# A change to a kernel

A Trainium2 kernel in Tile. Each change is traced through the code before it is run; then its result is given, and at the end why.

## The inputs

From the reference program:

~~~python
D_MODEL = 1024
BATCH = 1
SEQ = 512
DEPTH = 2
CHUNK = 64
N_META = 16
Q_BLOCK = 128
ROPE_THETA = 500000.0
NORM_EPS = 1e-6
POOL_WINDOWS = (2, 4, 8, 16)
POOL_GROUP = D_MODEL // 8
POOL_WIDTH = POOL_GROUP * len(POOL_WINDOWS)
DA_HEADS = 4
DA_DIM = 64
DA_VDIM = 2 * DA_DIM
DA_QK = DA_HEADS * 2 * DA_DIM
DA_WIDTH = DA_HEADS * DA_VDIM
DA_ROPE = DA_DIM // 4
DA_SUBLN_EPS = 1e-5
RW_HEAD = 64
RW_WIDTH = D_MODEL // 2
RW_HEADS = RW_WIDTH // RW_HEAD
RW_DECAY_LORA = 64
RW_A_LORA = 64
RW_GATE_LORA = 128
RW_SHIFT_WIDTH = 3 * RW_WIDTH + RW_DECAY_LORA + RW_A_LORA + RW_GATE_LORA
RW_SPLITS = (RW_WIDTH, 2 * RW_WIDTH, 3 * RW_WIDTH, 3 * RW_WIDTH + RW_DECAY_LORA,
             3 * RW_WIDTH + RW_DECAY_LORA + RW_A_LORA)
RW_GN_EPS = 64e-5
N_BRANCH = 3
BRANCH_WIDTH = 512
IN_PARTS = (POOL_WIDTH, DA_QK, DA_QK, DA_WIDTH, RW_SHIFT_WIDTH, N_BRANCH * D_MODEL)
IN_WIDTH = sum(IN_PARTS)
IN_SPLITS = tuple(int(s) for s in np.cumsum(IN_PARTS)[:-1])
D_FF = 2816
~~~

The reference program's inputs, by name, type and shape:

~~~text
x: float32 [1, 512, 1024]
meta_tokens: float32 [16, 1024]
norm_mix: float32 [2, 1024]
norm_ffn: float32 [2, 1024]
norm_final: float32 [1024]
w_in: float32 [2, 1024, 6912]
pool_w: float32 [2, 4, 128, 128]
pool_scale: float32 [2, 512]
da_lambda: float32 [2, 4, 64]
da_subln: float32 [2, 128]
rw_mu: float32 [2, 1792]
rw_w0: float32 [2, 512]
rw_w2: float32 [2, 64, 512]
rw_a0: float32 [2, 512]
rw_a2: float32 [2, 64, 512]
rw_g2: float32 [2, 128, 512]
rw_k_k: float32 [2, 512]
rw_k_a: float32 [2, 512]
rw_r_k: float32 [2, 8, 64]
rw_lnx_w: float32 [2, 512]
rw_lnx_b: float32 [2, 512]
w_branch: float32 [2, 3, 512, 1024]
w_out: float32 [2, 1024, 1024]
ffn_up: float32 [2, 1024, 5632]
ffn_conv: float32 [2, 3, 5632]
ffn_down: float32 [2, 2816, 1024]
~~~

## The kernel

This version passes the check below. Parts that the changes do not touch are left out, as marked.

~~~python
import math
from contextlib import ExitStack
import numpy as np
import concourse.bass as bass
import concourse.tile as tile
from concourse import mybir
from concourse._compat import with_exitstack
F32 = mybir.dt.float32
F32R = mybir.dt.float32r
AF = mybir.ActivationFunctionType
ALU = mybir.AluOpType
AX = mybir.AxisListType
PSUM = bass.MemoryType.PSUM
DRAM = bass.MemoryType.DRAM
D = 1024
KT = 8
L = 528
META = 16
DEPTH = 2
FF = 22
CH = 64
NCH = 9
PAD = 48
LP = L + PAD
NEG = -3.0e38
WINDOWS = (2, 4, 8, 16)
V_NM, V_NF, V_MU, V_W0, V_A0, V_KK, V_KA, V_RK = 0, 8, 16, 30, 34, 38, 42, 46
V_LNW, V_LNB, V_PSC, V_SUB, V_CONV = 50, 54, 58, 62, 63
NV = 63 + 132
T_POOL, T_Q, T_K, T_V, T_R, T_RK, T_RV, T_LORA, T_GL, T_GATE = 0, 4, 8, 12, 16, 20, 24, 28, 29, 30
class Build:
    def __init__(self, ctx, tc, ins, out, st):
# ... lines 33 to 36 left out
        self.const = ctx.enter_context(tc.tile_pool(name="const", bufs=1))
        self.wp = ctx.enter_context(tc.tile_pool(name="wp", bufs=2))
        self.xp = ctx.enter_context(tc.tile_pool(name="xp", bufs=8))
        self.pg = ctx.enter_context(tc.tile_pool(name="pg", bufs=1, space=PSUM))
# ... lines 41 to 43 left out
        self.dr = ctx.enter_context(tc.tile_pool(name="dr", bufs=1, space=DRAM))
        self.sp = st.enter_context(tc.tile_pool(name="start", bufs=1, side="right"))
        self.xin = self.sp.tile([128, KT, L], F32, name="xin")
        self.vecs = [self.load("vec", NV, None, ins["vec"][0])]
        self.warm = self.const.tile([128, 1], F32, name="warm")
        nc.gpsimd.memset(self.warm, 0.0)
        nc.scalar.copy(self.warm, self.warm)
        self.ready = []
        for k in range(0, KT, 2):
            nc.sync.dma_start(self.xin[:, k:k + 2], ins["xT"][:, k:k + 2])
            if k < 4:
                self.ready.append(self.raw_weights(ins["w_in"][0, T_Q][:, k * 256:k * 256 + 512], 512))
        c = self.load("consts", 7 * 128 + 64)
        self.ident, self.ones, self.blk, self.cen, self.spread, self.mask = (
            c[:, i * 128:(i + 1) * 128] for i in range(6))
        self.eye2 = c[:, 768:832]
        self.sums, self.means = c[:, 896:928], c[:, 928:960]
        self.vecs.append(self.const.tile([128, NV], F32, name="vec_b"))
        nc.sync.dma_start(self.vecs[1], ins["vec"][1])
        self.eps = {}
        for v in (1e-6, 1e-5, 64e-5):
            t = self.const.tile([128, 1], F32, name=f"eps{len(self.eps)}")
            nc.gpsimd.memset(t, v)
            self.eps[v] = t
    def nm(self, s):
        self.n += 1
        return f"{s}_{self.n}"
    def load(self, name, w, pool=None, src=None, eng=None):
        t = (pool or self.const).tile([128, w], F32, tag=f"ld_{name}", name=self.nm(name))
        (eng or self.nc.sync).dma_start(t, self.ins[name] if src is None else src)
        return t
    def psum(self, st, two=1, single=2):
        self.psc = st.enter_context(self.tc.tile_pool(name=self.nm("psc"), bufs=1, space=PSUM, reuse_waits="tile"))
        self.nss, self.ncc = two, single
    def psg(self, lane=None):
        if lane is None:
            self.flip ^= 1
            lane = "gf"[self.flip]
        if lane == "s":
            return self.pss()
        return self.pg.tile([128, 2, 512], F32, tag=lane, name=self.nm(lane))
    def pss(self):
        return self.psc.tile([128, 2, 512], F32, tag="s", name=self.nm("s"), bufs=self.nss)
    def pc(self):
        return self.psc.tile([128, 512], F32, tag="c", name=self.nm("c"), bufs=self.ncc)
    def pn(self):
        return self.psc.tile([128, 512], F32, tag="n", name=self.nm("n"))
    def wtile(self, kind, dt, cols, pool):
        nb = FILLBUFS if pool else MAINBUFS
        if pool is not None and pool is self.wide:
            nb = WIDEBUFS
        tag = ("raw", "whi", "wlo")[kind]
        return (pool or self.wp).tile([128, 512], dt, tag=tag, name=self.nm(tag), bufs=nb[kind])[:, :cols]
    def raw_weights(self, src, cols, pool=None):
        raw = self.wtile(0, F32, cols, pool)
        self.nc.sync.dma_start(raw, src)
        return raw
    def weights(self, src, cols, pool=None):
        nc = self.nc
        raw = self.ready.pop(0) if self.ready else self.raw_weights(src, cols, pool)
        hi, lo = self.wtile(1, F32R, cols, pool), self.wtile(2, F32R, cols, pool)
        nc.scalar.copy(hi, raw)
        nc.vector.tensor_tensor(lo, raw, hi.bitcast(F32), ALU.subtract)
        return hi, lo
    def gemm(self, src, xh, xl, c0, n, lane=None, pool=None):
        nc = self.nc
        nk = len(xh)
        ps = self.psg(lane)
        nh = n // 2
        for k0 in range(0, nk, 4):
            kn = min(4, nk - k0)
            hi, lo = self.weights(src[:, k0 * 128:(k0 + kn) * 128], kn * 128, pool)
            for k in range(kn):
                ks = slice(k * 128, k * 128 + 128)
                for j, (w, x) in enumerate(((hi, xh), (hi, xl), (lo, xh))):
                    for h in range(2):
# ... lines 120 to 123 left out
    @staticmethod
    def v2(ap):
        return ap.rearrange("p (h n) -> p h n", h=2)
    def fmm(self, ps, lhsT, rhs, n):
        nh = n // 2
        for h in range(2):
            self.nc.tensor.matmul(ps[:, h, :nh], lhsT, rhs[:, h * nh:(h + 1) * nh], start=True, stop=True)
        return ps[:, :, :nh]
    def stat_add(self, acc, x, k, tmp):
        nc = self.nc
        if k == 0:
            nc.scalar.activation(acc, x, AF.Square)
        else:
            sq = tmp()
            nc.scalar.activation(sq, x, AF.Square)
            nc.vector.tensor_tensor(acc, acc, sq, ALU.add)
    def split(self, hi, lo, src, scale):
        nc = self.nc
        nc.scalar.activation(hi, src, AF.Copy, scale=scale)
        nc.vector.scalar_tensor_tensor(lo, src, scale, hi.bitcast(F32), ALU.mult, ALU.subtract)
    def rstd_of(self, acc):
        nc = self.nc
        w, m = L // 6, 6
        ps = self.pss()
        for i in range(m):
            nc.tensor.matmul(ps[:w, 0, i:i + 1], acc[:, i * w:(i + 1) * w], self.ones[:, :1], start=True, stop=True)
        r = self.xp.tile([128, m], F32, tag="rsmall", name=self.nm("rsmall"), bufs=1)[:w]
        nc.scalar.activation(r, ps[:w, 0, :m], AF.Sqrt, bias=self.eps[1e-6][:w])
        nc.vector.reciprocal(r, r)
        dg = acc[:w].rearrange("p (a b) -> p a b", a=m)
        nc.vector.tensor_tensor(dg, self.ident[:w, :w].unsqueeze(1).broadcast_to([w, m, w]),
                                r.unsqueeze(2).broadcast_to([w, m, w]), ALU.mult)
        ps = self.fmm(self.pss(), self.ones[:w], acc[:w], L)
        rstd = self.xp.tile([128, L], F32, tag="rstd", name=self.nm("rstd"), bufs=1)
        nc.scalar.activation(self.v2(rstd), ps, AF.Copy, scale=float(D))
        return rstd
    def rsqrt_neg2(self, v, r):
        nc = self.nc
        nc.scalar.activation(r, v, AF.Sqrt)
        nc.vector.reciprocal(r, r)
        nc.vector.tensor_tensor(v, v, r, ALU.mult)
        nc.vector.tensor_tensor(v, v, r, ALU.mult)
        nc.vector.scalar_tensor_tensor(v, v, -3.0, r, ALU.add, ALU.mult)
    def xtile(self, tag):
        return self.xp.tile([128, L], F32R, tag=tag, name=self.nm(tag))
def attention_phase(B, l, vec, xh, xl, rstd, merged_dram, xsrc, c0, n):
    nc, tc = B.nc, B.tc
    li = 0.8 - 0.6 * math.exp(-0.3 * l)
    with ExitStack() as st:
        ap = st.enter_context(tc.tile_pool(name=f"att{l}", bufs=1, reuse_waits="tile"))
        B.psum(st)
        def T(tag, bufs=1, shape=(128, L), dt=F32):
            return ap.tile(list(shape), dt, tag=tag, name=B.nm(tag), bufs=bufs)
        ropec = B.load("rope_c", L, ap)
        ropes = B.load("rope_s", L, ap)
        lamv = B.load("lam", 256, ap, B.ins["lam"][l])
        ptab = B.load("pool_tab", 64, ap)
        poolw = B.load("pool_w", 512, ap, B.ins["pool_w"][l])
        pr = T("lam_pr", shape=(128, 2, 64))
        lv = lamv.rearrange("p (a b c) -> p a b c", a=2, b=2)
        nc.vector.tensor_tensor(pr, lv[:, :, 0, :], lv[:, :, 1, :], ALU.mult)
        ls = T("lam_s", shape=(128, 2))
        nc.vector.tensor_reduce(ls, pr, AX.X, ALU.add)
        nc.scalar.activation(ls, ls, AF.Exp)
        nlam = T("nlam", shape=(128, 1))
        nc.vector.tensor_tensor(nlam, ls[:, 1:2], ls[:, 0:1], ALU.subtract)
        nc.vector.tensor_scalar(nlam, nlam, -li, None, ALU.add)
        sub = T("sub", shape=(128, 1))
        nc.vector.tensor_scalar(sub, vec[:, V_SUB:V_SUB + 1], 1.0 - li, None, ALU.mult)
        B.wide = ap
        bh = [[T(f"bh{i}", 4, dt=F32R) for _ in range(4)] for i in range(2)]
# ... lines 195 to 198 left out
        def rope(tidx, lane="g"):
            ps = B.gemm(B.ins["w_in"][l, tidx], xh, xl, 0, L, lane)
            raw = T("qraw", 2)
            nc.scalar.copy(B.v2(raw), ps)
            q = T("q" if tidx < T_K else "k", 2)
            nc.vector.tensor_tensor(B.v2(q), ps, B.v2(ropec), ALU.mult)
            sh = T("qsh", 2)
            nc.vector.stream_shuffle(sh, raw, perm)
            nc.vector.tensor_tensor(sh, sh, ropes, ALU.mult)
            nc.vector.tensor_tensor(q, q, sh, ALU.add)
            return q
        def softmax_tile(h, q, k, vt, vm, o, ss, j):
# ... lines 211 to 319 left out
        def pool_linear(g, pooled):
            ps = B.fmm(B.psg("f"), poolw[:, g * 128:(g + 1) * 128], pooled, L)
            B.split(B.v2(bh[0][g]), B.v2(bl[0][g]), ps, vec[:, V_PSC + g:V_PSC + g + 1])
# ... lines 323 to 345 left out
KAP = 0.5 * math.exp(-0.5)
def rwkv_phase(B, l, vec, xh, xl, merged_dram, xsrc, xdst, c0, n):
    nc, tc = B.nc, B.tc
    ident = B.ident
    nh = n // 2
    with ExitStack() as st:
        rp = st.enter_context(tc.tile_pool(name=f"rw{l}", bufs=1, reuse_waits="tile"))
        sp = ExitStack()
        B.psum(sp, 2)
        sub = sp.enter_context(tc.tile_pool(name=f"rwp{l}", bufs=1, reuse_waits="tile"))
        def H():
            return sub.tile([128, 1184], F32, tag="h", name=B.nm("h"), bufs=HEAP)
        def H2(w):
            t = H()
            return t[:, :w], t[:, 592:592 + w]
        def T(tag, shape, bufs=1, dt=F32):
            return rp.tile(list(shape), dt, tag=tag, name=B.nm(tag), bufs=bufs)
# ... lines 363 to 375 left out
        def mixed(tidx, out, tmp):
            ps = B.gemm(B.ins["w_in"][l, tidx], xh, xl, 0, L, MIXLANE)
            i = tidx - T_R
            nc.gpsimd.memset(out[:, :PAD], 0.0)
            nc.gpsimd.memset(tmp[:, :1], 0.0)
            mu = vec[:, V_MU + i:V_MU + i + 1]
            nc.scalar.activation(B.v2(tmp[:, 1:1 + L]), ps, AF.Copy, scale=mu)
            nc.vector.scalar_tensor_tensor(B.v2(out[:, PAD:]), ps, omu[:, i:i + 1], B.v2(tmp[:, :L]),
                                           ALU.mult, ALU.add)
        lam = T("lamc", (128, NCH, 4))
        vy = T("vy", (128, 4, LP))
        Q = [T("q", (128, NCH, 2, 2, CH), 4) for _ in range(4)]
        GB = [T("gb", (128, NCH, 2, CH), 8) for _ in range(4)]
        BKT = [T("gb", (128, NCH, 2, CH), 8) for _ in range(4)]
        D1 = B.dr.tile([128, 1024], F32, tag=f"d1{l}", name=f"d1_{l}")
        D1c = B.dr.tile([8, 256], F32, tag=f"d1c{l}", name=f"d1c_{l}")
        D2 = B.dr.tile([128, 1024], F32, tag=f"d2{l}", name=f"d2_{l}")
        D3 = B.dr.tile([64, 1024], F32, tag=f"d3{l}", name=f"d3_{l}")
        D2c = B.dr.tile([8, 256], F32, tag=f"d2c{l}", name=f"d2c_{l}")
        bon = [B.dr.tile([128, 2, L], F32, tag=f"bon{l}{p}", name=f"bon_{l}_{p}") for p in range(4)]
        thd = [B.dr.tile([128, 2, L], F32, tag=f"thd{l}{p}", name=f"thd_{l}_{p}") for p in range(KT)]
        c3 = lambda ap: ap.rearrange("p (c t) -> p c t", c=NCH)
        def flat2(t):
            f = t.rearrange("p c e k -> p (c e k)")
            return f[:, :LP], f[:, LP:]
        vcol = lambda o, p: vec[:, o + p:o + p + 1]
        def decays(p):
            ps = B.pss()
            for h in range(2):
                nc.tensor.matmul(ps[:, h, :288], w2a2[0:64, p * 128:(p + 1) * 128],
                                 lora[0:64, h * 288:(h + 1) * 288], start=True, stop=True)
            ld, cs = H2(LP)
            nc.scalar.activation(B.v2(ld), ps[:, :, :288], AF.Tanh, scale=0.5, bias=w0h[:, p:p + 1])
            nc.scalar.activation(ld, ld, AF.Identity, scale=-KAP, bias=mkap)
            nc.vector.tensor_tensor_scan(cs, smask, ld, 0.0, ALU.mult, ALU.add)
            e2, sq = H2(NCH * 65)
            e2, sq = e2.rearrange("p (c t) -> p c t", c=NCH), sq[:, :LP]
            nc.gpsimd.memset(e2[:, :, 0:1], 1.0)
            nc.scalar.activation(e2[:, :, 1:], c3(cs), AF.Exp)
            e3 = cs
            nc.scalar.activation(e3, cs, AF.Exp, scale=-1.0)
            nc.gpsimd.tensor_copy(lam[:, :, p:p + 1], e2[:, :, 64:65])
            ps = B.pss()
            for h in range(2):
                nc.tensor.matmul(ps[:, h, :288], w2a2[64:128, p * 128:(p + 1) * 128],
                                 lora[64:128, h * 288:(h + 1) * 288], start=True, stop=True)
            tha = ld
            nc.scalar.activation(B.v2(tha), ps[:, :, :288], AF.Tanh, scale=0.5, bias=a0h[:, p:p + 1])
            return e2, e3, tha, sq
        def keys(p):
            k, kb, sq = flat2(GB[p])[0], *flat2(BKT[p])
            mixed(T_RK + p, k, kb)
            nc.scalar.activation(sq, k, AF.Square, scale=vcol(V_KK, p))
            rows = slice(32 * p, 32 * p + 32)
            for h in range(2):
                nc.tensor.matmul(kk2[rows, h, :288], B.sums, sq[:, h * 288:(h + 1) * 288], start=True, stop=True)
        def inputs(p):
            kb, tmp = flat2(BKT[p])
            mixed(T_R + p, flat2(GB[p])[1], tmp)
            mixed(T_RV + p, vy[:, p, :], kb)
        def operands(p, e2, e3, tha, sq):
            k, r = flat2(GB[p])
            kb = flat2(BKT[p])[0]
            rows = slice(32 * p, 32 * p + 32)
            ps = B.fmm(B.pss(), B.spread[rows], kkr[rows], LP)
            kkn = sq
            nc.vector.scalar_tensor_tensor(B.v2(kkn), B.v2(k), kkh[:, p:p + 1], ps, ALU.mult, ALU.mult)
            q = Q[p]
            bk = sub.tile([128, NCH, 3, CH], F32, tag="bk", name=B.nm("bk"), bufs=BKB)
            nc.vector.scalar_tensor_tensor(q[:, :, 0, 0, :], c3(kkn), -2.0, e2[:, :, 0:64], ALU.mult, ALU.mult)
            nc.vector.tensor_tensor(q[:, :, 0, 1, :], c3(r), e2[:, :, 1:65], ALU.mult)
            nc.scalar.copy(q[64:128, :, 1], q[64:128, :, 0])
            nc.vector.scalar_tensor_tensor(kb, tha, 1.0, kkn, ALU.add, ALU.mult)
            nc.scalar.activation(tha, tha, AF.Identity, scale=kah[:, p:p + 1], bias=oka[:, p:p + 1])
            kp = tha
            nc.vector.tensor_tensor(kp, k, tha, ALU.mult)
            nc.vector.tensor_tensor(bk[:, :, 1, :], c3(kb), c3(e3), ALU.mult)
            nc.vector.tensor_tensor(bk[:, :, 2, :], c3(kp), c3(e3), ALU.mult)
            nc.scalar.copy(bk[64:128, :, 0, :], bk[64:128, :, 2, :])
            nc.vector.scalar_tensor_tensor(kp, kp, vcol(V_RK, p), r, ALU.mult, ALU.mult)
            ps = B.fmm(B.pss(), B.blk, kp[:, PAD:], L)
            bo = sq[:, :L]
            nc.vector.tensor_tensor(B.v2(bo), ps, B.v2(vy[:, p, PAD:]), ALU.mult)
            nc.sync.dma_start(bon[p][:, 0], bo)
            return bk
        def products(p, bk):
            q, gb = Q[p], GB[p]
            for g in range(3):
                ps = B.pss()
                for eo in range(2):
                    s = slice(64 * eo, 64 * eo + 64)
                    for i in range(3):
                        c = 3 * g + i
                        nc.tensor.matmul(ps[:, eo, i * 128:(i + 1) * 128],
                                         bk[s, c, 1 - eo:3 - eo].rearrange("p a b -> p (a b)"),
                                         q[s, c, eo].rearrange("p a b -> p (a b)"), start=True, stop=True)
                for eo in range(2):
                    s = slice(64 * eo, 64 * eo + 64)
                    t = slice(64 - 64 * eo, 128 - 64 * eo)
                    view = ps[:, eo, :384].rearrange("p (c t) -> p c t", c=3)
                    mk = B.mask.unsqueeze(1).broadcast_to([128, 3, 128])
                    cc = slice(3 * g, 3 * g + 3)
                    nc.scalar.copy(gb[s, cc, 0], view[s, :, :64])
                    nc.vector.tensor_tensor(gb[s, cc, 1], view[s, :, 64:], mk[s, :, 64:], ALU.mult)
# ... lines 480 to 486 left out
                dst = D1c[p * 2 + eo:p * 2 + eo + 1].rearrange("a (s t) -> (a s) t", s=16)
                nc.sync.dma_start(dst, gb[64 * eo + 48:64 * eo + 64, 0, 0, 48:64])
            for a, b in ((0, 5), (5, 9)):
                ps = B.pss()
                for eo in range(2):
                    s = slice(64 * eo, 64 * eo + 64)
                    for c in range(a, b):
                        nc.tensor.transpose(ps[:, eo, (c - a) * 64:(c - a + 1) * 64],
                                            bk[s, c, 1 - eo:3 - eo].rearrange("p a b -> p (a b)"), ident[s, s])
                nc.scalar.copy(BKT[p][:, a:b].rearrange("p c e k -> p e c k"),
                               ps[:, :, :(b - a) * 64].rearrange("p e (c k) -> p e c k", k=64))
        lora, gl = H2(LP)
        kk2 = B.pss()
        kkr, bk, dec, gts = None, {}, {}, {}
        for c, p in ((t[0], int(t[1:])) for t in ORDER.split()):
            if c == "l":
                t0 = H()[:, :LP]
                if p:
                    mixed(T_GL, gl, t0)
                    nc.scalar.activation(gl, gl, AF.Tanh, scale=0.5)
                    nc.vector.tensor_scalar(gl, gl, 0.5, 0.5, ALU.mult, ALU.add)
                else:
                    mixed(T_LORA, lora, t0)
                    nc.scalar.activation(lora[0:64], lora[0:64], AF.Tanh)
            elif c == "k":
                keys(p)
            elif c == "n":
                kkr, t0 = H2(LP)
                nc.vector.tensor_scalar(B.v2(kkr), kk2[:, :, :288], 1e-24, None, ALU.max)
                B.rsqrt_neg2(kkr, t0)
            elif c == "i":
                inputs(p)
            elif c == "d":
                dec[p] = decays(p)
            elif c == "o":
                bk[p] = operands(p, *dec[p])
            elif c == "p":
                products(p, bk[p])
            elif c == "g":
                if p % 2 == 0:
                    gts = H2(L)
                ps = B.fmm(B.pss(), g2[:, p * 128:(p + 1) * 128], gl[:, PAD:], L)
                nc.scalar.copy(B.v2(gts[p % 2]), ps)
                nc.sync.dma_start(bon[p][:, 1], gts[p % 2])
        held = {}
        def gate(i, lane, pool):
# ... lines 533 to 538 left out
            t = T("th", (128, L), 2)[:, :n]
            nc.scalar.activation(B.v2(t), ps, AF.Tanh, scale=0.5)
            if br < 2:
                m = mu[:, br, :n]
                nc.vector.scalar_tensor_tensor(m, t, 1.0, m, ALU.add, ALU.mult)
            if br == 1:
                t = mu[:, 0, :n]
                nc.vector.tensor_tensor(t, t, mu[:, 1, :n], ALU.add)
            if br:
                nc.sync.dma_start(thd[d][:, br - 1, :n], t)
# ... lines 549 to 555 left out
        cq = st.enter_context(tc.tile_pool(name=f"rwc{l}", bufs=1, reuse_waits="tile"))
        iq_st = ExitStack()
        sub = iq_st.enter_context(tc.tile_pool(name=f"rwi{l}", bufs=1, reuse_waits="tile"))
        ahead = ExitStack()
        ahead.enter_context(tc.high_priority(offset=dp))
        def invert(m, xt, tmp, lanes, sz):
            nc.gpsimd.memset(xt[:lanes], 0.0)
            nc.gpsimd.memset(xt[:lanes].rearrange("p a b -> p (a b)")[:, 0:sz * sz:sz + 1], 1.0)
            for i in range(1, sz):
                tv = tmp[:lanes, :i * i].rearrange("p (a b) -> p a b", a=i)
                nc.vector.tensor_tensor(tv, m[:lanes, 0:i, i].unsqueeze(1).broadcast_to([lanes, i, i]),
                                        xt[:lanes, 0:i, 0:i], ALU.mult)
                nc.vector.tensor_reduce(xt[:lanes, 0:i, i:i + 1], tv, AX.X, ALU.add)
        def I1():
            return sub.tile([128, 1024], F32, tag="i", name=B.nm("i"), bufs=4)
# ... lines 571 to 573 left out
        mx = cq.tile([128, 768], F32, tag="mx", name=B.nm("mx"))
# ... lines 575 to 583 left out
        XTs = [cq.tile([128, 4, 4, CH], F32, tag=f"xt{i}", name=B.nm("xt")) for i in range(2)]
        XT = [XTs[i // 2][:, 2 * (i % 2):2 * (i % 2) + 2] for i in range(4)]
# ... lines 586 to 605 left out
        for i in range(4):
# ... lines 607 to 615 left out
            for eo in range(2):
                s = slice(64 * eo + 32, 64 * eo + 64)
                nc.scalar.copy(zt[s], pz[s, :256])
            pz = B.pc()
            for cc in range(2):
                for p in range(4):
                    for eo in range(2):
                        j = (cc * 4 + p) * 32
                        s = slice(64 * eo + 32, 64 * eo + 64)
                        nc.tensor.matmul(pz[64 * eo:64 * eo + 32, j:j + 32], zt[s, j:j + 32],
                                         XT[i][s, cc, p, 32:64], start=True, stop=True)
            for eo in range(2):
                s = slice(64 * eo, 64 * eo + 32)
                nc.scalar.copy(XT[i][s, :, :, 32:64],
                               pz[s, :256].rearrange("p (c q t) -> p c q t", c=2, q=4))
        iq_st.close()
        sub = st.enter_context(tc.tile_pool(name=f"rws{l}", bufs=1, reuse_waits="tile"))
        def HM():
            return sub.tile([128, 1088], F32, tag="hm", name=B.nm("hm"), bufs=3)
        W = [None] * NCH
        q3 = lambda ap: ap.rearrange("p (q t) -> p q t", q=4)
        EO = ((0, slice(0, 64)), (1, slice(64, 128)))
        def time_major(c):
            pv = B.pn()
            if c < NCH:
                W[c] = sub.tile([128, 2, 2, 4, CH], F32, tag="w", name=B.nm("w"), bufs=3)
            for p in range(4):
                dst = slice(p * 128, (p + 1) * 128)
                if c == 0:
                    nc.tensor.matmul(pv[64:128, p * 128:p * 128 + 64], vy[:, p, 0:64], ident[:, 0:64],
                                     start=True, stop=True)
                elif c == NCH:
                    nc.tensor.transpose(pv[0:64, dst], vy[:, p, (c - 1) * 64:c * 64], ident)
                else:
                    nc.tensor.transpose(pv[:, dst], vy[:, p, (c - 1) * 64:(c + 1) * 64], ident)
            v = q3(pv)
            two = lambda ap: ap.unsqueeze(1).broadcast_to([64, 2, 4, CH])
            if c < NCH:
                nc.scalar.copy(W[c][64:128, :, 0], two(v[64:128, :, 0:64]))
            if c > 0:
                nc.scalar.copy(W[c - 1][0:64, :, 1], two(v[0:64, :, 64:128]))
        def bonus_gate(p, a, b):
            bg = sub.tile([128, 2, LP - CUT], F32, tag="bg", name=B.nm("bg"), bufs=2)[:, :, :b - a]
            nc.sync.dma_start(bg, bon[p][:, :, a - PAD:b - PAD])
            return bg
        def affine(p, a, b, yc, z, bg):
            nc.vector.scalar_tensor_tensor(yc, yc, lnh[:, p:p + 1], z, ALU.mult, ALU.mult)
            nc.vector.scalar_tensor_tensor(yc, yc, vec[:, V_LNB + p:V_LNB + p + 1], bg[:, 0], ALU.add, ALU.add)
            nc.vector.tensor_tensor(vy[:, p, a:b], yc, bg[:, 1], ALU.mult)
        def centre(p, a, b, pm, sq, var):
            y = vy[:, p, a:b]
            nc.tensor.matmul(pm, B.cen, y, start=True, stop=True)
            nc.scalar.activation(sq, pm, AF.Square)
            nc.vector.tensor_copy(y, pm)
            nc.tensor.matmul(var[32 * p:32 * p + 32], B.means, sq, start=True, stop=True)
        def scales(var, w):
            t = HM()
            z = t[:, :w]
            nc.vector.tensor_scalar(z, var, 64e-5, None, ALU.add)
            B.rsqrt_neg2(z, t[:, w:2 * w])
            return z
        def finish(p, a, b, z, pz):
            rows = slice(32 * p, 32 * p + 32)
            nc.tensor.matmul(pz, B.spread[rows], z[rows], start=True, stop=True)
            affine(p, a, b, vy[:, p, a:b], pz, bonus_gate(p, a, b))
        early = {}
        def norm_early(i):
            a, b = PAD, CUT
            w = b - a
            ps = B.pn()
            if i == 0:
                t = HM()
                for p in range(4):
                    centre(p, a, b, ps[:, :w], t[:, p * w:(p + 1) * w], ps[:, 256:256 + w])
                early["z"] = scales(ps[:, 256:256 + w], w)
            else:
                for p in ((), (0, 1), (2,), (3,))[i]:
                    finish(p, a, b, early["z"], ps[:, 256 * (p % 2):256 * (p % 2) + w])
        def norm_late():
            a, b = CUT, LP
            w = b - a
            t = HM()
            def four():
                ps, pb, pc = B.pss(), B.pn(), B.pc()
                return ps[:, 0, :w], ps[:, 1, :w], pb[:, :w], pc[:, :w]
            var = B.psg("g")[:, 0, :w]
            pm = four()
            for p in range(4):
                centre(p, a, b, pm[p], t[:, p * w:(p + 1) * w], var)
            z = scales(var, w)
            pz = four()
            for p in range(4):
                finish(p, a, b, z, pz[p])
                split_part(p, a, b)
        def split_part(p, a, b):
            o = slice(a - PAD, b - PAD)
            nc.scalar.copy(chi[:, p, o], vy[:, p, a:b])
            nc.vector.tensor_tensor(clo[:, p, o], vy[:, p, a:b], chi[:, p, o].bitcast(F32), ALU.subtract)
        def heads(f):
            for p in range(4):
                for eo, s in EO:
                    f(p, eo, s, slice(p * 64, (p + 1) * 64))
        def by_parity(f):
            for eo, s in EO:
                for p in range(4):
                    f(p, eo, s, slice(p * 64, (p + 1) * 64))
        time_major(0)
        time_major(1)
        for eo, s in EO:
            nc.gpsimd.memset(W[0][s, 0, eo], 0.0)
        for c in range(NCH):
            w = W[c]
            pu = B.pss()
            py = B.pc()
            Pc = sub.tile([128, 256], F32, tag="pc", name=B.nm("pcs"), bufs=2)
            xt = lambda s, p: XT0[s, p] if c == 0 else XT[(c - 1) // 2][s, (c - 1) % 2, p]
            by_parity(lambda p, eo, s, j: nc.tensor.matmul(
                pu[s, eo, j], Q[p][:, c, eo, 0, :], w[:, 0, eo, p, :], start=True, stop=True))
            nc.vector.tensor_copy(Pc[0:64], pu[0:64, 0, :256])
            nc.scalar.copy(Pc[64:128], pu[64:128, 1, :256])
            heads(lambda p, eo, s, j: nc.tensor.matmul(
                py[s, j], w[:, 0, eo, p, :], Q[p][:, c, eo, 1, :], start=(p == 0), stop=False))
            by_parity(lambda p, eo, s, j: nc.tensor.matmul(
                pu[s, eo, 256 + p * 64:320 + p * 64], xt(s, p), Pc[s, j], start=True, stop=True))
            nc.vector.tensor_copy(w[0:64, 1, 0], q3(pu[0:64, 0, 256:]))
            nc.scalar.copy(w[64:128, 1, 1], q3(pu[64:128, 1, 256:]))
            if c < NCH - 1:
                pS = B.psg("g")
                by_parity(lambda p, eo, s, j: nc.tensor.matmul(
                    pS[s, eo, j], BKT[p][:, c, eo, :], w[:, 1, eo, p, :], start=True, stop=True))
                for eo, s in EO:
                    lb = lam[s, c, :].unsqueeze(2).broadcast_to([64, 4, 64])
                    st_new = q3(pS[s, eo, :256])
                    if c:
                        nc.vector.tensor_tensor(w[s, 0, eo], w[s, 0, eo], st_new, ALU.add)
                        st_new = w[s, 0, eo]
                    nc.vector.tensor_tensor(W[c + 1][s, 0, eo], st_new, lb, ALU.mult)
# ... lines 753 to 768 left out
        for d in range(KT):
# ... lines 770 to 772 left out
            mo, t = mo[:, 0, :n], mo[:, 1, :n]
            nc.vector.scalar_tensor_tensor(B.v2(t), B.v2(t), 1.0, up, ALU.add, ALU.mult)
            nc.vector.tensor_tensor(t, t, mo, ALU.add)
            if d % 2 == 0:
                mht, mlt = T("gb", (128, 2, L), 8, F32R), T("gb", (128, 2, L), 8, F32R)
# ... lines 778 to 784 left out
        for d in range(KT):
# ... lines 786 to 789 left out
            if c0:
                nc.gpsimd.memset(xn[:, :c0], 0.0)
            nc.vector.tensor_tensor(B.v2(xn[:, c0:]), B.v2(xo[:, c0:]), ps, ALU.add)
            nc.sync.dma_start(xdst(d), xn)
            B.stat_add(acc, xn, d, lambda: T("th", (128, L), 2))
            h, lo = B.xtile("xh"), B.xtile("xl")
            B.split(h, lo, xn, vec[:, V_NF + d:V_NF + d + 1])
            fh.append(h)
            fl.append(lo)
            if l == DEPTH - 1:
                B.to_token_major(xn, d, xo[:, :512])
        return fh, fl, B.rstd_of(acc)
HEAP = 6
BKB = 2
MIXLANE = None
ORDER = 'k0 k1 k2 k3 l0 n0 d0 i0 o0 p0 i1 d1 o1 p1 i2 d2 o2 p2 i3 d3 o3 p3 l1 g0 g1 g2 g3'
MAINBUFS = (3, 3, 3)
FILLBUFS = (2, 2, 2)
WIDEBUFS = (2, 2, 2)
CUT = 304
FILL = (0, 15, 24)
def ffn_phase(B, l, vec, fh, fl, rstd, xsrc, xdst):
    nc, tc = B.nc, B.tc
    last = l == DEPTH - 1
    c0 = 12 if last else 0
    n = L - c0
    na = 512 if last else L
    with ExitStack() as st:
        fp = st.enter_context(tc.tile_pool(name=f"ffn{l}", bufs=1, reuse_waits="tile"))
        B.psum(st)
        def T(tag, bufs=1, shape=(128, L), dt=F32):
            return fp.tile(list(shape), dt, tag=tag, name=B.nm(tag), bufs=bufs)
        us = [T(f"u{i}", shape=(128, L + 2)) for i in range(4)]
        for u in us:
            nc.gpsimd.memset(u[:, :2], 0.0)
        ah, al = [], []
        def conv(tidx, u, out):
            ps = B.gemm(B.ins["ffn_up"][l, tidx], fh, fl, c0, n)
            nc.vector.tensor_tensor(B.v2(u[:, 2 + c0:]), ps, B.v2(rstd[:, c0:]), ALU.mult)
            w = lambda t: vec[:, V_CONV + 44 * t + tidx:V_CONV + 44 * t + tidx + 1]
            o = L - na
            nc.scalar.activation(out, u[:, o:o + na], AF.Copy, scale=w(0))
            nc.vector.scalar_tensor_tensor(out, u[:, o + 1:o + 1 + na], w(1), out, ALU.mult, ALU.add)
            nc.vector.scalar_tensor_tensor(out, u[:, o + 2:o + 2 + na], w(2), out, ALU.mult, ALU.add)
        for j in range(FF):
            g = T("cg", 2)[:, :na]
# ... lines 836 to 867 left out
        def square_sum(t, hf):
            nc.scalar.activation(junk, xtm[:, t, hf * 512:(hf + 1) * 512], AF.Square, accum_out=ss[:, t, hf:hf + 1])
# ... lines 870 to 873 left out
            def products(t, k):
                for j, (a, w) in enumerate(((ah, 0), (al, 0), (ah, 1))):
                    nc.tensor.matmul(pt[t // 2][:, t % 2, :], a[k][:, t * 128:t * 128 + 128], ws[k][w],
                                     start=(k == 0 and j == 0), stop=(k == FF - 1 and j == 2))
# ... lines 878 to 901 left out
def hybrid_stream_kernel(ctx: ExitStack, tc: tile.TileContext, ins: dict, out: bass.AP):
    nc = tc.nc
    st = ExitStack()
    B = Build(ctx, tc, ins, out, st)
    xin, sp = B.xin, B.sp
    xs = [[B.dr.tile([128, L], F32, tag=f"xs{i}{d}", name=f"xs_{i}_{d}") for d in range(KT)] for i in range(3)]
    md = [[B.dr.tile([128, 2, L], F32, tag=f"md{i}{d}", name=f"md_{i}_{d}") for d in range(KT)] for i in range(DEPTH)]
    B.xtm = B.dr.tile([128, 4, D], F32, tag="xtm", name="xtm")
    def to_token_major(xn, d, tmp):
        ps = B.pc()
        for t in range(4):
            nc.tensor.transpose(ps[:, t * 128:(t + 1) * 128], xn[:, META + t * 128:META + (t + 1) * 128], B.ident)
        nc.scalar.copy(tmp, ps)
        nc.sync.dma_start(B.xtm[:, :, d * 128:(d + 1) * 128], tmp.rearrange("p (a b) -> p a b", a=4))
    B.to_token_major = to_token_major
    acc = sp.tile([128, L], F32, name="acc0")
# ... lines 918 to 924 left out
    for k in range(KT):
        B.stat_add(acc, xin[:, k], k, lambda: sp.tile([128, L], F32, tag="sq", name=B.nm("sq"), bufs=2))
# ... lines 927 to 929 left out
    for l in range(DEPTH):
# ... lines 931 to 934 left out
        if l == 0:
            src, dst = (lambda d: ins["xT"][:, d]), (lambda d: xs[0][d])
        else:
            src, dst = (lambda d: xs[1][d]), (lambda d: xs[2][d])
        xh, xl = attention_phase(B, l, vec, xh, xl, rstd, md[l], src, c0, n)
        fh, fl, frs = rwkv_phase(B, l, vec, xh, xl, md[l], src, dst, c0, n)
        r = ffn_phase(B, l, vec, fh, fl, frs, (lambda d: xs[0][d]), (lambda d: xs[1][d]))
        if not last:
            xh, xl, rstd = r
def prepare(x, meta_tokens, norm_mix, norm_ffn, norm_final, w_in, pool_w, pool_scale,
            da_lambda, da_subln, rw_mu, rw_w0, rw_w2, rw_a0, rw_a2, rw_g2, rw_k_k, rw_k_a,
            rw_r_k, rw_lnx_w, rw_lnx_b, w_branch, w_out, ffn_up, ffn_conv, ffn_down):
    A = np.asarray
    c = np.ascontiguousarray
    f = np.float32
    o = {}
    xa = np.concatenate([A(meta_tokens), A(x)[0]], axis=0)
    o["xT"] = c(xa.T.reshape(KT, 128, L).transpose(1, 0, 2))
    def tiles(w, kt):
        lead = w.shape[:-2]
        nt = w.shape[-1] // 128
        w = w.reshape(*lead, kt, 128, nt, 128)
        r = len(lead)
        return c(w.transpose(*range(r), r + 2, r + 1, r, r + 3)).reshape(*lead, nt, 128, kt * 128)
    o["w_in"] = tiles(A(w_in), KT)
    o["w_out"] = tiles(A(w_out), KT)
# ... lines 961 to 963 left out
    o["ffn_down0"] = tiles(fd[0], FF)
    o["ffn_down1"] = c(fd[1].reshape(FF, 128, 2, 512).transpose(2, 0, 1, 3))
    col = lambda v, k: A(v).reshape(DEPTH, k, 128).transpose(0, 2, 1)
    o["vec"] = c(np.concatenate([
        col(norm_mix, 8), col(norm_ffn, 8), col(rw_mu, 14), col(rw_w0, 4), col(rw_a0, 4), col(rw_k_k, 4),
        col(rw_k_a, 4), col(A(rw_r_k).reshape(DEPTH, 512), 4), col(rw_lnx_w, 4), col(rw_lnx_b, 4),
        col(pool_scale, 4), col(da_subln, 1), col(A(ffn_conv).reshape(DEPTH, -1), 132)], axis=2))
    o["lam"] = c(np.broadcast_to(A(da_lambda).reshape(DEPTH, 1, 256), (DEPTH, 128, 256)))
    o["norm_final"] = c(np.broadcast_to(A(norm_final)[None], (128, D)))
    o["pool_w"] = c(A(pool_w).transpose(0, 2, 1, 3)).reshape(DEPTH, 128, 512)
    o["w2a2"] = np.concatenate([A(rw_w2), A(rw_a2)], axis=1)
    o["g2"] = c(A(rw_g2))
    blk = np.kron(np.eye(2, dtype=f), np.ones((64, 64), f))
    s, t = np.arange(64)[:, None], np.arange(64)[None]
    m = np.concatenate([(s < t), (s <= t)], axis=1).astype(f)
    heads = np.zeros((128, 32), f)
    heads[:64, 0] = heads[64:, 1] = 1.0
    spread = np.tile(heads.T, (4, 1))
    eye2 = np.concatenate([np.eye(64, dtype=f)] * 2, axis=0)
    o["consts"] = c(np.concatenate([
        np.eye(128), np.full((128, 128), 1.0 / D), blk, np.eye(128) - blk / 64, spread,
        np.concatenate([m, m], axis=0), eye2, eye2, heads, heads / 64], axis=1).astype(f))
    sm = np.ones((128, LP), f)
    sm[:, ::CH] = 0.0
    o["scan_mask"] = sm
    pos = np.arange(L, dtype=f)
    inv = (f(500000.0) ** (-np.arange(0, 16, 2, dtype=f) / f(16))).astype(f)
    ang = (pos[:, None] * inv[None]).astype(f)
    cos, sin = np.cos(ang).astype(f).T, np.sin(ang).astype(f).T
    rc, rs = np.ones((128, L), f), np.zeros((128, L), f)
    for b in (0, 64):
        rc[b:b + 8], rc[b + 8:b + 16] = cos, cos
        rs[b:b + 8], rs[b + 8:b + 16] = -sin, sin
    o["rope_c"], o["rope_s"] = rc, rs
    pt = np.zeros((4, 16), f)
    for g, w in enumerate(WINDOWS):
        pt[g] = 1.0 / np.minimum(np.arange(1, 17), w)
    o["pool_tab"] = c(np.broadcast_to(pt.reshape(1, 64), (128, 64)))
    return o
def kernel(**inputs):
    import concourse.bacc as bacc
    from concourse.bass_utils import run_bass_kernel_spmd
    arrays = prepare(**inputs)
    nc = bacc.Bacc("TRN2", target_bir_lowering=False, num_devices=1)
    ins = {k: nc.dram_tensor(f"in_{k}_dram", a.shape, mybir.dt.from_np(a.dtype), kind="ExternalInput").ap()
           for k, a in arrays.items()}
    out = nc.dram_tensor("out_0_dram", (512, D), F32, kind="ExternalOutput").ap()
    with tile.TileContext(nc) as tc:
        hybrid_stream_kernel(tc, ins, out)
    r = run_bass_kernel_spmd(nc, [{f"in_{k}_dram": a for k, a in arrays.items()}], core_ids=[0])
    return r.results[0]["out_0_dram"].reshape(1, 512, D)
~~~

## The check

Each version is built for the chip and then run in the instruction-level simulator with its race detector on. The run must end, and the outputs must be finite and agree with the reference within bounds. A version can fail by a data race, a semaphore race, a deadlock, NaN or inf, wrong values, a read of memory that it has not written, or a refusal by the build. The simulator fills memory that was never written with NaN and refuses most reads of bytes that still belong to an earlier tile. Tile gives a tile its slot at its first write; tiles of one tag take their slots in the order in which the code first writes them, while other ready work may be reordered; a deadlock over slots is found when the kernel is built.

## Change 1, to the kernel above

~~~diff
--- before.py
+++ after.py
@@ -53,13 +53,15 @@
             nc.sync.dma_start(self.xin[:, k:k + 2], ins["xT"][:, k:k + 2])
             if k < 4:
                 self.ready.append(self.raw_weights(ins["w_in"][0, T_Q][:, k * 256:k * 256 + 512], 512))
-        c = self.load("consts", 7 * 128 + 64)
-        self.ident, self.ones, self.blk, self.cen, self.spread, self.mask = (
-            c[:, i * 128:(i + 1) * 128] for i in range(6))
-        self.eye2 = c[:, 768:832]
-        self.sums, self.means = c[:, 896:928], c[:, 928:960]
+        c = self.load("consts", 5 * 128 + 64)
+        self.ident, self.ones, self.blk, self.cen, self.mask = (
+            c[:, i * 128:(i + 1) * 128] for i in range(5))
+        self.eye2 = c[:, 640:704]
         self.vecs.append(self.const.tile([128, NV], F32, name="vec_b"))
         nc.sync.dma_start(self.vecs[1], ins["vec"][1])
+        c = self.load("heads", 640)
+        self.sums = [c[:, 32 * p:32 * p + 32] for p in range(4)]
+        self.spread = [c[:, 128 + 128 * p:256 + 128 * p] for p in range(4)]
         self.eps = {}
         for v in (1e-6, 1e-5, 64e-5):
             t = self.const.tile([128, 1], F32, name=f"eps{len(self.eps)}")
@@ -157,13 +159,22 @@
         rstd = self.xp.tile([128, L], F32, tag="rstd", name=self.nm("rstd"), bufs=1)
         nc.scalar.activation(self.v2(rstd), ps, AF.Copy, scale=float(D))
         return rstd
-    def rsqrt_neg2(self, v, r):
+    def head_sums(self, out, p, x):
+        q = x.shape[-1] // 4
+        for i in range(4):
+            self.nc.tensor.matmul(out[32 * i:32 * i + 32], self.sums[p], x[:, i * q:(i + 1) * q],
+                                  start=(p == 0), stop=(p == 3))
+    def rsqrt_neg2(self, out, v, r):
         nc = self.nc
+        q = v.shape[-1]
+        nc.gpsimd.memset(out, 0.0)
         nc.scalar.activation(r, v, AF.Sqrt)
         nc.vector.reciprocal(r, r)
         nc.vector.tensor_tensor(v, v, r, ALU.mult)
         nc.vector.tensor_tensor(v, v, r, ALU.mult)
-        nc.vector.scalar_tensor_tensor(v, v, -3.0, r, ALU.add, ALU.mult)
+        for i in range(4):
+            s = slice(32 * i, 32 * i + 32)
+            nc.vector.scalar_tensor_tensor(out[s, i * q:(i + 1) * q], v[s], -3.0, r[s], ALU.add, ALU.mult)
     def xtile(self, tag):
         return self.xp.tile([128, L], F32R, tag=tag, name=self.nm(tag))
 def attention_phase(B, l, vec, xh, xl, rstd, merged_dram, xsrc, c0, n):
@@ -426,9 +437,7 @@
             k, kb, sq = flat2(GB[p])[0], *flat2(BKT[p])
             mixed(T_RK + p, k, kb)
             nc.scalar.activation(sq, k, AF.Square, scale=vcol(V_KK, p))
-            rows = slice(32 * p, 32 * p + 32)
-            for h in range(2):
-                nc.tensor.matmul(kk2[rows, h, :288], B.sums, sq[:, h * 288:(h + 1) * 288], start=True, stop=True)
+            B.head_sums(kk2, p, sq)
         def inputs(p):
             kb, tmp = flat2(BKT[p])
             mixed(T_R + p, flat2(GB[p])[1], tmp)
@@ -436,8 +445,7 @@
         def operands(p, e2, e3, tha, sq):
             k, r = flat2(GB[p])
             kb = flat2(BKT[p])[0]
-            rows = slice(32 * p, 32 * p + 32)
-            ps = B.fmm(B.pss(), B.spread[rows], kkr[rows], LP)
+            ps = B.fmm(B.pss(), B.spread[p], kkr, LP)
             kkn = sq
             nc.vector.scalar_tensor_tensor(B.v2(kkn), B.v2(k), kkh[:, p:p + 1], ps, ALU.mult, ALU.mult)
             q = Q[p]
@@ -496,7 +504,7 @@
                 nc.scalar.copy(BKT[p][:, a:b].rearrange("p c e k -> p e c k"),
                                ps[:, :, :(b - a) * 64].rearrange("p e (c k) -> p e c k", k=64))
         lora, gl = H2(LP)
-        kk2 = B.pss()
+        kk2 = B.pss()[:, 0, :LP // 4]
         kkr, bk, dec, gts = None, {}, {}, {}
         for c, p in ((t[0], int(t[1:])) for t in ORDER.split()):
             if c == "l":
@@ -511,9 +519,10 @@
             elif c == "k":
                 keys(p)
             elif c == "n":
-                kkr, t0 = H2(LP)
-                nc.vector.tensor_scalar(B.v2(kkr), kk2[:, :, :288], 1e-24, None, ALU.max)
-                B.rsqrt_neg2(kkr, t0)
+                kkr = sub.tile([128, LP + LP // 2], F32, tag="kkr", name=B.nm("kkr"))
+                kkr, v, r = kkr[:, :LP], kkr[:, LP:LP + LP // 4], kkr[:, LP + LP // 4:]
+                nc.vector.tensor_scalar(v, kk2, 1e-24, None, ALU.max)
+                B.rsqrt_neg2(kkr, v, r)
             elif c == "i":
                 inputs(p)
             elif c == "d":
@@ -662,21 +671,20 @@
             nc.vector.scalar_tensor_tensor(yc, yc, lnh[:, p:p + 1], z, ALU.mult, ALU.mult)
             nc.vector.scalar_tensor_tensor(yc, yc, vec[:, V_LNB + p:V_LNB + p + 1], bg[:, 0], ALU.add, ALU.add)
             nc.vector.tensor_tensor(vy[:, p, a:b], yc, bg[:, 1], ALU.mult)
-        def centre(p, a, b, pm, sq, var):
+        def centre(p, a, b, pm, sq):
             y = vy[:, p, a:b]
             nc.tensor.matmul(pm, B.cen, y, start=True, stop=True)
             nc.scalar.activation(sq, pm, AF.Square)
             nc.vector.tensor_copy(y, pm)
-            nc.tensor.matmul(var[32 * p:32 * p + 32], B.means, sq, start=True, stop=True)
-        def scales(var, w):
+        def scales(var):
             t = HM()
-            z = t[:, :w]
-            nc.vector.tensor_scalar(z, var, 64e-5, None, ALU.add)
-            B.rsqrt_neg2(z, t[:, w:2 * w])
-            return z
+            q = var.shape[-1]
+            v = t[:, 4 * q:5 * q]
+            nc.vector.tensor_scalar(v, var, 1.0 / 64, 64e-5, ALU.mult, ALU.add)
+            B.rsqrt_neg2(t[:, :4 * q], v, t[:, 5 * q:6 * q])
+            return t[:, :4 * q]
         def finish(p, a, b, z, pz):
-            rows = slice(32 * p, 32 * p + 32)
-            nc.tensor.matmul(pz, B.spread[rows], z[rows], start=True, stop=True)
+            nc.tensor.matmul(pz, B.spread[p], z, start=True, stop=True)
             affine(p, a, b, vy[:, p, a:b], pz, bonus_gate(p, a, b))
         early = {}
         def norm_early(i):
@@ -686,8 +694,10 @@
             if i == 0:
                 t = HM()
                 for p in range(4):
-                    centre(p, a, b, ps[:, :w], t[:, p * w:(p + 1) * w], ps[:, 256:256 + w])
-                early["z"] = scales(ps[:, 256:256 + w], w)
+                    centre(p, a, b, ps[:, :w], t[:, p * w:(p + 1) * w])
+                for p in range(4):
+                    B.head_sums(ps[:, 256:256 + w // 4], p, t[:, p * w:(p + 1) * w])
+                early["z"] = scales(ps[:, 256:256 + w // 4])
             else:
                 for p in ((), (0, 1), (2,), (3,))[i]:
                     finish(p, a, b, early["z"], ps[:, 256 * (p % 2):256 * (p % 2) + w])
@@ -698,11 +708,12 @@
             def four():
                 ps, pb, pc = B.pss(), B.pn(), B.pc()
                 return ps[:, 0, :w], ps[:, 1, :w], pb[:, :w], pc[:, :w]
-            var = B.psg("g")[:, 0, :w]
+            var = B.psg("g")[:, 0, :w // 4]
             pm = four()
             for p in range(4):
-                centre(p, a, b, pm[p], t[:, p * w:(p + 1) * w], var)
-            z = scales(var, w)
+                centre(p, a, b, pm[p], t[:, p * w:(p + 1) * w])
+                B.head_sums(var, p, t[:, p * w:(p + 1) * w])
+            z = scales(var)
             pz = four()
             for p in range(4):
                 finish(p, a, b, z, pz[p])
@@ -799,7 +810,7 @@
             if l == DEPTH - 1:
                 B.to_token_major(xn, d, xo[:, :512])
         return fh, fl, B.rstd_of(acc)
-HEAP = 6
+HEAP = 5
 BKB = 2
 MIXLANE = None
 ORDER = 'k0 k1 k2 k3 l0 n0 d0 i0 o0 p0 i1 d1 o1 p1 i2 d2 o2 p2 i3 d3 o3 p3 l1 g0 g1 g2 g3'
@@ -976,13 +987,15 @@
     blk = np.kron(np.eye(2, dtype=f), np.ones((64, 64), f))
     s, t = np.arange(64)[:, None], np.arange(64)[None]
     m = np.concatenate([(s < t), (s <= t)], axis=1).astype(f)
-    heads = np.zeros((128, 32), f)
-    heads[:64, 0] = heads[64:, 1] = 1.0
-    spread = np.tile(heads.T, (4, 1))
     eye2 = np.concatenate([np.eye(64, dtype=f)] * 2, axis=0)
     o["consts"] = c(np.concatenate([
-        np.eye(128), np.full((128, 128), 1.0 / D), blk, np.eye(128) - blk / 64, spread,
-        np.concatenate([m, m], axis=0), eye2, eye2, heads, heads / 64], axis=1).astype(f))
+        np.eye(128), np.full((128, 128), 1.0 / D), blk, np.eye(128) - blk / 64,
+        np.concatenate([m, m], axis=0), eye2], axis=1).astype(f))
+    heads = np.zeros((128, 4, 32), f)
+    for p in range(4):
+        heads[:64, p, 2 * p] = heads[64:, p, 2 * p + 1] = 1.0
+    spread = np.tile(heads.transpose(2, 1, 0), (4, 1, 1))
+    o["heads"] = np.concatenate([heads.reshape(128, 128), spread.reshape(128, 512)], axis=1)
     sm = np.ones((128, LP), f)
     sm[:, ::CH] = 0.0
     o["scan_mask"] = sm
~~~

### Trace

1. Hunks in order.
- `__init__`: `consts` shrinks from 960 to 704 columns; a new `heads` tile of 640 columns joins `const`. `sums` and `spread` become lists of four; `means` goes.
- `head_sums` is new (PSUM quadrants, accumulating over p); `rsqrt_neg2` gains `out`.
- `keys` and `operands` use the new forms; `kk2` becomes 144 columns of one bank.
- `n` takes a new tag `kkr` (864 columns) from `sub`.
- `centre`, `scales`, `finish`, `norm_early`, `norm_late`: the variance is summed in packed form.
- `HEAP` 6 to 5; `prepare` builds new `consts` and `heads`.

2. Do the host arrays match the slices? `consts` is 128 (eye) + 128 (1/D) + 128 (blk) + 128 (cen) + 128 (mask) + 64 (eye2) = 704 columns. The load asks for `5 * 128 + 64` = 704. Mask sits at 512:640 and `eye2` at 640:704, as sliced. `heads` is 128 + 512 = 640, float32. `load("heads", 640)` reads `self.ins["heads"]`, and `kernel` makes one input per key of `prepare`'s dict. Both tiles are written whole by their DMAs before any use, so the new names have writers.

3. Contents of `sums[p]`: rows 0..63 have a one in column 2p, rows 64..127 in column 2p+1. `spread` transposes to [32, 4, 128] and tiles by 4 to [128, 4, 128]. Block p, row r, column m is one where r mod 32 = 2p + (m >= 64). `spread[p]` = `c[:, 128 + 128 * p:256 + 128 * p]`; p=3 gives 512:640. All in range.

4. Does `head_sums` cover `kk2`? `sq` is 576 wide, so q = 144. For p=0, i=0: columns 0:144 go to partitions 0:32. For i=3, columns 432:576 go to 96:128. All 128 partitions by 144 columns are written, equal to `LP // 4`. Each p adds zeros to the rows of the other pairs and its sums to rows 2p, 2p+1 of each quadrant. Output starts 0/32/64/96 are the column-tile positions.

5. Does the accumulation survive? `start=(p == 0)` fires once per quadrant. The Trainium skill's PSUM page says `first_mm` clears the bank over only the quadrants written, so i=1's start does not clear quadrant 0. Between k0 and k3 the other matmuls are `mixed`, on lanes "g"/"f", which are other tiles. `l0` uses those lanes also. Nothing else writes `kk2`'s bank before `n0`, which reads it after p=3. Closed by the separate bank.

6. Does `norm_early` break it? There `ps` is a single-bank "n" tile: `ps[:, :w]` with w = 304 - 48 = 256, and sums at 256:320. Each `centre` matmul has `start=True` on all four quadrants of that same bank. If one ran between `head_sums` p=0 and p=1, bits would clear and p=1 would overwrite. The code now issues all four `centre` calls first, and only then the `head_sums` loop. Could the scheduler lift `head_sums` 0 ahead of `centre` 3, since its columns differ? Two TensorE accesses of one bank within a tensor are kept in queue order by bank-level tracking, so issue order holds, and the PSUM page states that MATMULs start and complete in program order. No start falls inside the group.

7. Against the readers in that bank: Square (ScalarE) and `tensor_copy` (VectorE) read `ps[:, :w]` while `head_sums` may be ready. Same-bank pairs on different engines are serialised by Tile, so no collision follows.

8. `norm_late`: w = 576 - 304 = 272, w // 4 = 68. `var` is bank 0 of a "g" tile; the `pm` tiles are two banks of "s", one of "n", one of "c". `centre` p=1 after `head_sums` p=0 therefore starts in a different bank. The interleaved loop is safe there, where step 6's split was needed.

9. `rsqrt_neg2` packed: for the first use q = 144, `out` = columns 0:576, `v` = 576:720, `r` = 720:864, disjoint. `memset(out, 0.0)` on GpSimd touches SBUF only and precedes the VectorE writes by a tracked overlap. i=0 writes partitions 0:32, columns 0:144; i=3 writes 96:128, columns 432:576. Inputs `v[s]`, `r[s]` and output start in one quadrant, which closes the VectorE quadrant hazard. In `scales`, q=68: 4q = 272, v ends at 340, r at 408 of 1088; q=64 ends at 384.

10. Do values come out right? For column block i, only quadrant i of `kkr` is non-zero. `spread[p]` sums rows 2p+e of all quadrants, so one real term remains. Unused rows give max(0, 1e-24): sqrt 1e-12, reciprocal 1e12, result -2e12, times zero weight: finite and zero. The matmul now contracts 128 rows; memset plus the four writes cover every row and column, so no NaN enters. In `scales`, `1.0 / 64` followed by `64e-5` replaces the removed `means`, equal to the former variance plus eps. Result (1 - 3)·r = -2r, as before.

11. `HEAP = 5`: can the heap stall? `lora/gl` holds one slot to g3. `kkr` formerly held one through o3 and now has its own tag. `l0` temp takes a slot and frees. Each d takes two (`ld/cs`, `e2/sq`), freed after o. In order, d0..o0 then d1..o1: peak 1 + 2 = 3, with two spare for overlap. The tail, l1's temp and two `gts`, peaks at 1 + 1 + 1. First writes follow code order: `lora` memset before `t0`. No cycle.

12. HM slots: `norm_early(0)` takes the squares tile and the z tile, as before; z stays until call 3. Late takes two more. Three buffers, unchanged counts. PSUM tags are unchanged.

13. Space. The rwp pool changes by -4736 + 3456 = -1280 B; `const` by 1344·4 - 960·4 = +1536 B. During projection the net is +256 B, elsewhere +1536 B per partition. Several pools' tiles lie in omitted lines, so the total cannot be formed; growth is small.

14. Remaining callers. Printed uses of `spread`, `sums`, `rsqrt_neg2`, `centre`, `scales` all follow the new signatures; no printed `means` remains. Uses in omitted lines cannot be judged.

15. Weighing: no fault is established. The riskiest new access is the four-step accumulation at `ps[:, 256:256 + w // 4]`, sharing a bank with `centre`'s starts; it is closed by the separate `for p in range(4)` loop after the `centre` loop. Residual doubt is SBUF space. The forecast is a pass.

Verdict before the run: it passes the check (chance of passing: 84 in 100).

### Result

The version passed the check.

## Why change 1 passed

A near version failed with a data race:

~~~text
PsumBankConflict: PSUM bank conflict (core 0): PE WRITE(s_619_3275) and the earlier PE WRITE(s_619_3275) both use PSUM bank 6, partitions 0-31, and nothing orders them: the earlier instruction is PE instruction #1733 and engine PE is only synchronized with PE instructions through #1667. PSUM collision: two Tensor Engine matmuls from different row tiles (stationary operands at SBUF partitions 0 and 32, tiling mode 32x128) write the same PSUM bank quadrant (partitions 0-127 and 0-127) without ordering. The PE array runs different row tiles of one tiling mode concurrently; on trn2 this is NRT error 1004 (PSUM_COLLISION) at 4 or more fp32 columns per matmul and silently wrong sums at 1-2 columns [cut]
~~~

From that version to this one (the hunks that bear on the fault; 4 others are left out):

~~~diff
--- before.py
+++ after.py
@@ -159,19 +160,20 @@
         nc.scalar.activation(self.v2(rstd), ps, AF.Copy, scale=float(D))
         return rstd
-    def head_sums(self, out, w, p, x):
+    def head_sums(self, out, p, x):
         q = x.shape[-1] // 4
         for i in range(4):
-            self.nc.tensor.matmul(out[32 * i:32 * i + 32], w[p], x[:, i * q:(i + 1) * q],
+            self.nc.tensor.matmul(out[32 * i:32 * i + 32], self.sums[p], x[:, i * q:(i + 1) * q],
                                   start=(p == 0), stop=(p == 3))
-    def head_spread(self, out, p, z, i):
-        rows = slice(32 * i, 32 * i + 32)
-        self.nc.tensor.matmul(out, self.spread[p][rows], z[rows], start=True, stop=True)
-    def rsqrt_neg2(self, v, r):
+    def rsqrt_neg2(self, out, v, r):
         nc = self.nc
+        q = v.shape[-1]
+        nc.gpsimd.memset(out, 0.0)
         nc.scalar.activation(r, v, AF.Sqrt)
         nc.vector.reciprocal(r, r)
         nc.vector.tensor_tensor(v, v, r, ALU.mult)
         nc.vector.tensor_tensor(v, v, r, ALU.mult)
-        nc.vector.scalar_tensor_tensor(v, v, -3.0, r, ALU.add, ALU.mult)
+        for i in range(4):
+            s = slice(32 * i, 32 * i + 32)
+            nc.vector.scalar_tensor_tensor(out[s, i * q:(i + 1) * q], v[s], -3.0, r[s], ALU.add, ALU.mult)
     def xtile(self, tag):
         return self.xp.tile([128, L], F32R, tag=tag, name=self.nm(tag))
@@ -444,8 +446,5 @@
             k, r = flat2(GB[p])
             kb = flat2(BKT[p])[0]
-            ps = B.pss()
-            for i in range(4):
-                B.head_spread(ps[:, i // 2, (i % 2) * 144:(i % 2) * 144 + 144], p, kkr, i)
-            ps = ps[:, :, :288]
+            ps = B.fmm(B.pss(), B.spread[p], kkr, LP)
             kkn = sq
             nc.vector.scalar_tensor_tensor(B.v2(kkn), B.v2(k), kkh[:, p:p + 1], ps, ALU.mult, ALU.mult)
@@ -521,8 +520,8 @@
                 keys(p)
             elif c == "n":
-                t0 = sub.tile([128, LP // 2], F32, tag="kkr", name=B.nm("kkr"))
-                kkr, t0 = t0[:, :LP // 4], t0[:, LP // 4:]
-                nc.vector.tensor_scalar(kkr, kk2, 1e-24, None, ALU.max)
-                B.rsqrt_neg2(kkr, t0)
+                kkr = sub.tile([128, LP + LP // 2], F32, tag="kkr", name=B.nm("kkr"))
+                kkr, v, r = kkr[:, :LP], kkr[:, LP:LP + LP // 4], kkr[:, LP + LP // 4:]
+                nc.vector.tensor_scalar(v, kk2, 1e-24, None, ALU.max)
+                B.rsqrt_neg2(kkr, v, r)
             elif c == "i":
                 inputs(p)
@@ -673,21 +672,18 @@
             nc.vector.scalar_tensor_tensor(yc, yc, vec[:, V_LNB + p:V_LNB + p + 1], bg[:, 0], ALU.add, ALU.add)
             nc.vector.tensor_tensor(vy[:, p, a:b], yc, bg[:, 1], ALU.mult)
-        def centre(p, a, b, pm, sq, var):
+        def centre(p, a, b, pm, sq):
             y = vy[:, p, a:b]
             nc.tensor.matmul(pm, B.cen, y, start=True, stop=True)
             nc.scalar.activation(sq, pm, AF.Square)
             nc.vector.tensor_copy(y, pm)
-            B.head_sums(var, B.means, p, sq)
         def scales(var):
             t = HM()
-            w = var.shape[-1]
-            z = t[:, :w]
-            nc.vector.tensor_scalar(z, var, 64e-5, None, ALU.add)
-            B.rsqrt_neg2(z, t[:, w:2 * w])
-            return z
+            q = var.shape[-1]
+            v = t[:, 4 * q:5 * q]
+            nc.vector.tensor_scalar(v, var, 1.0 / 64, 64e-5, ALU.mult, ALU.add)
+            B.rsqrt_neg2(t[:, :4 * q], v, t[:, 5 * q:6 * q])
+            return t[:, :4 * q]
         def finish(p, a, b, z, pz):
-            q = (b - a) // 4
-            for i in range(4):
-                B.head_spread(pz[:, i * q:(i + 1) * q], p, z, i)
+            nc.tensor.matmul(pz, B.spread[p], z, start=True, stop=True)
             affine(p, a, b, vy[:, p, a:b], pz, bonus_gate(p, a, b))
         early = {}
@@ -699,5 +695,7 @@
                 t = HM()
                 for p in range(4):
-                    centre(p, a, b, ps[:, :w], t[:, p * w:(p + 1) * w], ps[:, 256:256 + w // 4])
+                    centre(p, a, b, ps[:, :w], t[:, p * w:(p + 1) * w])
+                for p in range(4):
+                    B.head_sums(ps[:, 256:256 + w // 4], p, t[:, p * w:(p + 1) * w])
                 early["z"] = scales(ps[:, 256:256 + w // 4])
             else:
~~~

The easiest place to break was the spread of packed statistics back over 128 partitions. The near version did it with `self.spread[p][rows], z[rows]`. For i=0 and i=1 that uses stationary operands at partitions 0 and 32, written to neighbouring columns of one bank. In `operands` these are `ps[:, 0, 0:144]` and `ps[:, 0, 144:288]`, with no other engine's access between them.

The message names that pair of row tiles in one "s" tile. The likely source is `operands`.

The rule comes from the message and from the Trainium skill's PSUM page: different row tiles may not write one bank and quadrant at once. Queue order does not order them.

This version contracts all 128 rows: `B.fmm(B.pss(), B.spread[p], kkr, LP)` and `nc.tensor.matmul(pz, B.spread[p], z, ...)`. Only one row tile remains. That needs zeros off the diagonal, supplied by `nc.gpsimd.memset(out, 0.0)`; the four quadrant writes fill only the diagonal blocks.

The kernel before the change also used `B.spread[rows]`. In `operands` each p had its own tile. In `norm_early`, p=0 and p=1 shared a bank, but `affine` on VectorE reads that bank between them, so Tile orders the pair through it.

On a chip. No chip run of this version is shown, and a pass in the simulator leaves that open.

The trace in hindsight. Step 10 came closest to deciding it: "The matmul now contracts 128 rows", with memset and the four writes covering `kkr`. It argued values and NaN only; row tiles were never asked about, and step 15 ranked the accumulation in `norm_early` as riskiest. 

Step 6 found a second fault of the near version: its `centre` called `head_sums` between starts in the same bank, which would clear the bits. That consequence is not run. This version lacks it, because the `head_sums` loop follows all four `centre` calls.

Steps 13 and 14 left the space total and unprinted callers open; the pass settles both for the build and simulator.

To carry over. When a matmul's contraction is cut to 32-row slices at different start partitions, check whether two slices write one PSUM bank and quadrant with nothing but queue order between them. If the cut is replaced by a full 128-row contraction, check that every off-block element is written to zero.
